# Rescheduling of the adaptive-modulation epilogue, the y transposes of the last chunk, and the evacuation and weight prefetch of the dense stream under attention

A Trainium2 kernel in Tile, reviewed for correctness before it was run.

## The reference

~~~python
import math
import jax, jax.numpy as jnp
from jax import lax
import numpy as np
D_MODEL = 1024
BATCH = 1
SEQ = 1024
DEPTH = 1
SSD_D_INNER = 1024
SSD_HEAD_DIM = 64
SSD_HEADS = SSD_D_INNER // SSD_HEAD_DIM
SSD_GROUPS = 2
SSD_D_STATE = 128
SSD_CONV = 4
SSD_CHUNK = 128
SSD_CONV_DIM = SSD_D_INNER + 2 * SSD_GROUPS * SSD_D_STATE
SSD_NORM_EPS = 1e-5
DA_HEADS = 8
DA_HEAD_DIM = 64
DA_WIDTH = DA_HEADS * 2 * DA_HEAD_DIM
ROPE_THETA = 500000.0
ROPE_DIM = DA_HEAD_DIM // 4
Q_BLOCK = 128
SUBLN_EPS = 1e-5
D_FF = 2816
FFN_CONV = 3
N_BRANCH = 2
NORM_EPS = 1e-6
IN_SPLITS = (
    SSD_D_INNER,
    SSD_D_INNER + SSD_CONV_DIM,
    SSD_D_INNER + SSD_CONV_DIM + SSD_HEADS,
    SSD_D_INNER + SSD_CONV_DIM + SSD_HEADS + DA_WIDTH,
    SSD_D_INNER + SSD_CONV_DIM + SSD_HEADS + 2 * DA_WIDTH,
    SSD_D_INNER + SSD_CONV_DIM + SSD_HEADS + 3 * DA_WIDTH,
)
IN_WIDTH = SSD_D_INNER + SSD_CONV_DIM + SSD_HEADS + 3 * DA_WIDTH + N_BRANCH * D_MODEL
kernel_name = 'hybrid_ssd_diffattn_gated_convffn'
def rms_norm(x, w, eps=NORM_EPS):
    xf = x.astype(jnp.float32)
    y = xf * lax.rsqrt(jnp.mean(xf * xf, axis=-1, keepdims=True) + eps)
    return (y * w.astype(jnp.float32)).astype(x.dtype)
def causal_dwconv(x, w, b):
    k, ch = w.shape
    y = lax.conv_general_dilated(x, w[:, None, :].astype(x.dtype), window_strides=(1,),
                                 padding=[(k - 1, 0)], dimension_numbers=('NWC', 'WIO', 'NWC'),
                                 feature_group_count=ch)
    return y + b.astype(x.dtype)
def rope_tables(seq):
    pos = jnp.arange(seq, dtype=jnp.float32)
    inv_freq = jnp.power(ROPE_THETA, -jnp.arange(0, ROPE_DIM, 2, dtype=jnp.float32) / ROPE_DIM)
    ang = pos[:, None] * inv_freq[None, :]
    return jnp.cos(ang), jnp.sin(ang)
def partial_rope(t, cos, sin):
    half = ROPE_DIM // 2
    r1 = t[..., :half].astype(jnp.float32)
    r2 = t[..., half:ROPE_DIM].astype(jnp.float32)
    cs, sn = cos[None, :, None, :], sin[None, :, None, :]
    rot = jnp.concatenate([r1 * cs - r2 * sn, r1 * sn + r2 * cs], axis=-1).astype(t.dtype)
    return jnp.concatenate([rot, t[..., ROPE_DIM:]], axis=-1)
def ssd_chunked(xs, dt, a, bm, cm):
    bsz, seq, nh, hp = xs.shape
    g, n = bm.shape[2], bm.shape[3]
    r = nh // g
    nc, l = seq // SSD_CHUNK, SSD_CHUNK
    xd = (xs.astype(jnp.float32) * dt[..., None]).reshape(bsz, nc, l, g, r, hp)
    la = (dt * a).reshape(bsz, nc, l, g, r)
    bc = bm.astype(jnp.float32).reshape(bsz, nc, l, g, n)
    cc = cm.astype(jnp.float32).reshape(bsz, nc, l, g, n)
    a_cum = jnp.cumsum(la, axis=2)
    seg = a_cum[:, :, :, None] - a_cum[:, :, None, :]
    causal = jnp.tril(jnp.ones((l, l), dtype=bool))[:, :, None, None]
    decay = jnp.exp(jnp.where(causal, seg, -jnp.inf))
    cb = jnp.einsum('bclgn,bcsgn->bclsg', cc, bc)
    y_diag = jnp.einsum('bclsgr,bcsgrp->bclgrp', cb[..., None] * decay, xd)
    decay_to_end = jnp.exp(a_cum[:, :, -1:] - a_cum)
    states = jnp.einsum('bclgn,bclgrp->bcgrpn', bc, xd * decay_to_end[..., None])
    chunk_decay = jnp.exp(a_cum[:, :, -1])
    def step(carry, inp):
        st, dec = inp
        return carry * dec[..., None, None] + st, carry
    init = jnp.zeros((bsz, g, r, hp, n), jnp.float32)
    _, prev = lax.scan(step, init, (jnp.swapaxes(states, 0, 1), jnp.swapaxes(chunk_decay, 0, 1)))
    prev = jnp.swapaxes(prev, 0, 1)
    y_off = jnp.einsum('bclgn,bcgrpn->bclgrp', cc, prev) * jnp.exp(a_cum)[..., None]
    return (y_diag + y_off).reshape(bsz, seq, nh, hp)
def ssd_branch(z, xbc, dt_raw, conv_w, conv_b, dt_bias, a_log, d_skip, norm_w):
    bsz, seq, _ = z.shape
    xbc = jax.nn.silu(causal_dwconv(xbc, conv_w, conv_b))
    xs, bm, cm = jnp.split(xbc, [SSD_D_INNER, SSD_D_INNER + SSD_GROUPS * SSD_D_STATE], axis=-1)
    xs = xs.reshape(bsz, seq, SSD_HEADS, SSD_HEAD_DIM)
    bm = bm.reshape(bsz, seq, SSD_GROUPS, SSD_D_STATE)
    cm = cm.reshape(bsz, seq, SSD_GROUPS, SSD_D_STATE)
    dt = jax.nn.softplus(dt_raw.astype(jnp.float32) + dt_bias.astype(jnp.float32))
    a = -jnp.exp(a_log.astype(jnp.float32))
    y = ssd_chunked(xs, dt, a, bm, cm)
    y = y + d_skip.astype(jnp.float32)[:, None] * xs.astype(jnp.float32)
    y = y.reshape(bsz, seq, SSD_D_INNER) * jax.nn.silu(z.astype(jnp.float32))
    yg = y.reshape(bsz, seq, SSD_GROUPS, SSD_D_INNER // SSD_GROUPS)
    yg = yg * lax.rsqrt(jnp.mean(yg * yg, axis=-1, keepdims=True) + SSD_NORM_EPS)
    return (yg.reshape(bsz, seq, SSD_D_INNER) * norm_w.astype(jnp.float32)).astype(z.dtype)
def diff_attention_branch(q, k, v, lq1, lk1, lq2, lk2, subln_w, cos, sin, lam_init):
    bsz, seq, _ = q.shape
    q = partial_rope(q.reshape(bsz, seq, 2 * DA_HEADS, DA_HEAD_DIM), cos, sin).transpose(0, 2, 1, 3)
    k = partial_rope(k.reshape(bsz, seq, 2 * DA_HEADS, DA_HEAD_DIM), cos, sin).transpose(0, 2, 1, 3)
    v = v.reshape(bsz, seq, DA_HEADS, 2 * DA_HEAD_DIM).transpose(0, 2, 1, 3)
    f32 = jnp.float32
    lam = (jnp.exp(jnp.sum(lq1.astype(f32) * lk1.astype(f32)))
           - jnp.exp(jnp.sum(lq2.astype(f32) * lk2.astype(f32))) + lam_init)
    scale = DA_HEAD_DIM ** -0.5
    outs = []
    for i in range(seq // Q_BLOCK):
        q0, q1 = i * Q_BLOCK, (i + 1) * Q_BLOCK
        s = jnp.einsum('bhqd,bhkd->bhqk', q[:, :, q0:q1], k[:, :, :q1]).astype(f32) * scale
        mask = jnp.arange(q1)[None, :] <= jnp.arange(q0, q1)[:, None]
        p = jax.nn.softmax(jnp.where(mask, s, -jnp.inf), axis=-1)
        p = p.reshape(bsz, DA_HEADS, 2, Q_BLOCK, q1)
        attn = (p[:, :, 0] - lam * p[:, :, 1]).astype(v.dtype)
        outs.append(jnp.einsum('bhqk,bhkd->bhqd', attn, v[:, :, :q1]))
    o = jnp.concatenate(outs, axis=2)
    o = rms_norm(o, subln_w, eps=SUBLN_EPS) * (1.0 - lam_init)
    return o.transpose(0, 2, 1, 3).reshape(bsz, seq, DA_WIDTH)
def setup_inputs(seed: int = 0) -> dict:
    key = jax.random.key(seed)
    ks = jax.random.split(key, 32)
    nrm = lambda k, shape, s: jax.random.normal(k, shape, jnp.float32) * s
    L = DEPTH
    dt0 = jnp.exp(jax.random.uniform(ks[7], (L, SSD_HEADS)) * (math.log(0.1) - math.log(0.001)) + math.log(0.001))
    return {
        'x': nrm(ks[0], (BATCH, SEQ, D_MODEL), 1.0),
        'c': nrm(ks[1], (BATCH, D_MODEL), 1.0),
        'w_ada': nrm(ks[2], (L, D_MODEL, 6 * D_MODEL), D_MODEL ** -0.5),
        'b_ada': nrm(ks[3], (L, 6 * D_MODEL), 0.02),
        'pre_norm1_w': 1.0 + nrm(ks[4], (L, D_MODEL), 0.05),
        'w_in': nrm(ks[5], (L, D_MODEL, IN_WIDTH), D_MODEL ** -0.5),
        'conv_ssd_w': nrm(ks[6], (L, SSD_CONV, SSD_CONV_DIM), SSD_CONV ** -0.5),
        'conv_ssd_b': nrm(ks[8], (L, SSD_CONV_DIM), 0.02),
        'dt_bias': dt0 + jnp.log(-jnp.expm1(-dt0)),
        'a_log': jnp.log(jax.random.uniform(ks[9], (L, SSD_HEADS), jnp.float32, 1.0, 16.0)),
        'd_skip': 1.0 + nrm(ks[10], (L, SSD_HEADS), 0.1),
        'ssd_norm_w': 1.0 + nrm(ks[11], (L, SSD_D_INNER), 0.05),
        'w_ssd_o': nrm(ks[12], (L, SSD_D_INNER, D_MODEL), SSD_D_INNER ** -0.5),
        'lambda_q1': nrm(ks[13], (L, DA_HEAD_DIM), 0.1),
        'lambda_k1': nrm(ks[14], (L, DA_HEAD_DIM), 0.1),
        'lambda_q2': nrm(ks[15], (L, DA_HEAD_DIM), 0.1),
        'lambda_k2': nrm(ks[16], (L, DA_HEAD_DIM), 0.1),
        'subln_w': 1.0 + nrm(ks[17], (L, 2 * DA_HEAD_DIM), 0.05),
        'w_attn_o': nrm(ks[18], (L, DA_WIDTH, D_MODEL), DA_WIDTH ** -0.5),
        'w_out': nrm(ks[19], (L, D_MODEL, D_MODEL), D_MODEL ** -0.5),
        'post_norm1_w': 1.0 + nrm(ks[20], (L, D_MODEL), 0.05),
        'pre_norm2_w': 1.0 + nrm(ks[21], (L, D_MODEL), 0.05),
        'w_up': nrm(ks[22], (L, D_MODEL, 2 * D_FF), D_MODEL ** -0.5),
        'conv_ffn_w': nrm(ks[23], (L, FFN_CONV, 2 * D_FF), FFN_CONV ** -0.5),
        'conv_ffn_b': nrm(ks[24], (L, 2 * D_FF), 0.02),
        'w_down': nrm(ks[25], (L, D_FF, D_MODEL), D_FF ** -0.5),
        'post_norm2_w': 1.0 + nrm(ks[26], (L, D_MODEL), 0.05),
    }
def reference(x, c, w_ada, b_ada, pre_norm1_w, w_in, conv_ssd_w, conv_ssd_b, dt_bias, a_log,
              d_skip, ssd_norm_w, w_ssd_o, lambda_q1, lambda_k1, lambda_q2, lambda_k2, subln_w,
              w_attn_o, w_out, post_norm1_w, pre_norm2_w, w_up, conv_ffn_w, conv_ffn_b, w_down,
              post_norm2_w):
    bsz, seq, _ = x.shape
    cos, sin = rope_tables(seq)
    for layer in range(DEPTH):
        lam_init = 0.8 - 0.6 * math.exp(-0.3 * layer)
        mod = jax.nn.silu(c) @ w_ada[layer] + b_ada[layer]
        sh1, sc1, g1, sh2, sc2, g2 = [m[:, None, :] for m in jnp.split(mod, 6, axis=-1)]
        h = rms_norm(x, pre_norm1_w[layer]) * (1.0 + sc1) + sh1
        proj = h @ w_in[layer]
        z, xbc, dt_raw, q, k, v, gates = jnp.split(proj, IN_SPLITS, axis=-1)
        y_ssd = ssd_branch(z, xbc, dt_raw, conv_ssd_w[layer], conv_ssd_b[layer], dt_bias[layer],
                           a_log[layer], d_skip[layer], ssd_norm_w[layer])
        y_att = diff_attention_branch(q, k, v, lambda_q1[layer], lambda_k1[layer], lambda_q2[layer],
                                      lambda_k2[layer], subln_w[layer], cos, sin, lam_init)
        gate_ssd, gate_att = jnp.split(jax.nn.sigmoid(gates), N_BRANCH, axis=-1)
        merged = gate_ssd * (y_ssd @ w_ssd_o[layer]) + gate_att * (y_att @ w_attn_o[layer])
        mix = merged @ w_out[layer]
        x = x + g1 * rms_norm(mix, post_norm1_w[layer])
        h2 = rms_norm(x, pre_norm2_w[layer]) * (1.0 + sc2) + sh2
        u = causal_dwconv(h2 @ w_up[layer], conv_ffn_w[layer], conv_ffn_b[layer])
        u_gate, u_val = jnp.split(u, 2, axis=-1)
        f = (jax.nn.gelu(u_gate, approximate=True) * u_val) @ w_down[layer]
        x = x + g2 * rms_norm(f, post_norm2_w[layer])
    return x
_drawn_inputs = setup_inputs
def setup_inputs(seed=0):
    import zlib
    import numpy as np
    out = dict(_drawn_inputs(seed))
    spreads = {}
    factors = {'conv_ssd_b': 7.216,
     'd_skip': 3.251,
     'lambda_q1': 5.786,
     'lambda_k1': 8.0,
     'lambda_q2': 5.696,
     'lambda_k2': 7.999,
     'subln_w': 3.504,
     'conv_ffn_b': 5.576}
    for name, (base, spread) in spreads.items():
        noise = np.random.default_rng([zlib.crc32(name.encode()), seed]).standard_normal(out[name].shape)
        drawn = base * np.exp(spread * noise) if base else spread * noise
        out[name] = __import__('jax').numpy.asarray(drawn.astype(out[name].dtype))
    for name, factor in factors.items():
        out[name] = (out[name] * factor).astype(out[name].dtype)
    return out
~~~

## The kernel before

This version passed the check below.

Parts that the change does not touch are left out, as marked.

~~~python
import math
from collections import deque
from contextlib import ExitStack
import numpy as np
import concourse.bass as bass
import concourse.tile as tile
from concourse import mybir
from concourse._compat import with_exitstack
F32 = mybir.dt.float32
F32R = mybir.dt.float32r
AF = mybir.ActivationFunctionType
ALU = mybir.AluOpType
AX = mybir.AxisListType
P = 128
D = 1024
S = 1024
HALF = 512
KD = D // P
NH = 16
NFF = 22
NSLOT = 43
WARM1, WARM2, WARM3 = 10, 14, 8
LAM_INIT = 0.8 - 0.6 * math.exp(-0.3 * 0)
NEG = -1.0e30
V_B1S, V_B1C, V_PN1, V_CW, V_CB, V_SUB, V_FW, V_FB = 0, 8, 16, 24, 72, 84, 85, 217
V_BA, V_PN2, V_PO1, V_PO2 = 261, 293, 301, 309
NVEC = 317
R_DTB, R_AL, R_DS, R_LAM = 0, 16, 32, 48
NROW = 48 + 256
class Slots:
# ... lines 31 to 34 left out
    def get(self, name, dtype=F32, shape=(P, D)):
        k = self.free_list.pop(0)
        t = self.pool.tile(list(shape), dtype, tag=f"s{k}", name=name, bufs=1)
# ... lines 38 to 50 left out
def kernel_body(ctx: ExitStack, tc: tile.TileContext, a: dict, out: bass.AP, dbg=None):
    nc = tc.nc
    V, A, G, T, SP = nc.vector, nc.scalar, nc.gpsimd, nc.tensor, nc.sync
    cp = ctx.enter_context(tc.tile_pool(name="cp", bufs=1))
    wp = ctx.enter_context(tc.tile_pool(name="wp", bufs=1))
    sp = ctx.enter_context(tc.tile_pool(name="sp", bufs=1))
    pp = ctx.enter_context(tc.tile_pool(name="pp", bufs=1, space=bass.MemoryType.PSUM))
    dp = ctx.enter_context(tc.tile_pool(name="dp", bufs=1, space=bass.MemoryType.DRAM))
    SL = Slots(sp, NSLOT)
    def const(name, shape, dtype=F32):
        return cp.tile(shape, dtype, tag=name, name=name)
    pairs_of_banks = ExitStack()
    pmm = pairs_of_banks.enter_context(tc.tile_pool(name="pmm", bufs=1, space=bass.MemoryType.PSUM))
    def ps_mm(name):
        return pmm.tile([P, 2, HALF], F32, tag="mm", name=name, bufs=2)
    def ps_wa(name):
        return pp.tile([P, HALF], F32, tag="wa", name=name, bufs=2)
    def ps_wb(name):
        return pp.tile([P, HALF], F32, tag="wb", name=name, bufs=1)
    def ps_wc(name):
        return pp.tile([P, HALF], F32, tag="wc", name=name, bufs=1)
# ... lines 72 to 74 left out
    def load_block(ap, name):
        raw = wp.tile([P, KD, P], F32, tag="wraw", name=f"{name}_raw", bufs=3)
        SP.dma_start(raw.rearrange("p k c -> p (k c)"), ap)
        hi = wp.tile([P, KD, P], F32R, tag="whi", name=f"{name}_hi", bufs=4)
        lo = wp.tile([P, KD, P], F32R, tag="wlo", name=f"{name}_lo", bufs=4)
        split(hi, lo, raw)
        return hi, lo
    def load_moving(src, k0, nk, c0, w, name):
        raw = wp.tile([P, nk, w], F32, tag="wraw", name=f"{name}_raw", bufs=3)
        SP.dma_start(raw, src[k0 * P : (k0 + nk) * P, c0 : c0 + w].rearrange("(k p) c -> p k c", p=P))
        hi = wp.tile([P, nk, w], F32R, tag="whi", name=f"{name}_hi", bufs=4)
        lo = wp.tile([P, nk, w], F32R, tag="wlo", name=f"{name}_lo", bufs=4)
# ... lines 87 to 98 left out
    def dump(name, ap):
        if dbg is not None and name in dbg:
            SP.dma_start(dbg[name], ap)
    xts = [SL.get(f"xt{i}") for i in range(8)]
# ... lines 103 to 128 left out
    KH = KD // 2
# ... lines 130 to 179 left out
    NF = 4
    firsts = (("w_xbc", 0), ("w_xbc", 1), ("w_gate", 0), ("w_gate", 1))
    raw0 = [wp.tile([P, KD, P], F32, tag="wraw", name=f"wf{b}_raw", bufs=3) for b in range(3)] + [raw3]
    w0 = [[wp.tile([P, KD, P], F32R, tag=f"w{n}", name=f"wf{b}_{n}", bufs=4) for n in ("hi", "lo")] for b in range(NF)]
# ... lines 184 to 206 left out
    def gate_load(j):
        gw[j] = wp.tile([P, KD, P], F32, tag="wraw", name=f"wgs{j}_raw", bufs=3)
        SP.dma_start(gw[j].rearrange("p k c -> p (k c)"), a["w_gate"][j])
    def gate_split(j, own=False):
        if own:
            hi, lo = [SL.get(f"wgs{j}_{n}", F32R, (P, KD, P)) for n in ("hi", "lo")]
        else:
            hi, lo = [wp.tile([P, KD, P], F32R, tag=f"w{n}", name=f"wgs{j}_{n}", bufs=4) for n in ("hi", "lo")]
# ... lines 215 to 230 left out
    HX = {"b11": [hT[k][0] for k in range(KH)], "b21": [hT[k + KH][0] for k in range(KH)], "b22": [hT[k + KH][1] for k in range(KH)]}
    b12 = [hT[k][1] for k in range(KH)]
    qscale = {"w_q": 0.125, "w_k": 1.0}
    rows = const("rows", [P, NROW])
    tri = const("tri", [P, P])
# ... lines 236 to 238 left out
    zd = [dp.tile([P, D], F32, tag=f"zd{i}", name=f"zd{i}") for i in range(8)]
    vd = [dp.tile([P, D], F32, tag=f"vd{i}", name=f"vd{i}") for i in range(8)]
    ytd = dp.tile([P, 2 * KD, S], F32, tag="ytd", name="ytd")
    gsd = [dp.tile([P, S], F32, tag=f"gsd{j}", name=f"gsd{j}") for j in range(8)]
    gad = [dp.tile([P, S], F32, tag=f"gad{j}", name=f"gad{j}") for j in range(8)]
    msd = [dp.tile([P, S], F32, tag=f"msd{j}", name=f"msd{j}") for j in range(8)]
    atd = [dp.tile([P, S], F32, tag=f"atd{j}", name=f"atd{j}") for j in range(8)]
    x1d = [dp.tile([P, D], F32, tag=f"x1d{i}", name=f"x1d{i}") for i in range(8)]
    KF = NFF // 2
    gld = {n: dp.tile([P, KF, HALF], F32, tag=f"gld_{n}", name=f"gld_{n}") for n in ("a11", "a12", "a22")}
    gld |= {n: dp.tile([P, KF, 2, HALF], F32, tag=f"gld_{n}", name=f"gld_{n}") for n in ("s12", "s34")}
    wtd = [dp.tile([P, KF, 2, HALF], F32, tag=f"wtd_{i}", name=f"wtd_{i}") for i in range(2)]
    qd = dp.tile([2, P, 8, S], F32, tag="qd", name="qd")
    khd = dp.tile([2, 64, 8, S], F32, tag="khd", name="khd")
    kld = dp.tile([2, 64, 8, S], F32, tag="kld", name="kld")
    acd = dp.tile([2 * NH, S], F32, tag="acd", name="acd")
    rowd = [dp.tile([1, D], F32, tag=f"rowd{i}", name=f"rowd{i}") for i in range(2)]
    xcd = dp.tile([P, 8, KD, P], F32, tag="xcd", name="xcd")
    h12d = [dp.tile([P, S], F32, tag=f"h12d{k}", name=f"h12d{k}") for k in range(KH)]
    def store_qk(kind, b, hi, lo, tok=slice(0, S)):
# ... lines 259 to 265 left out
        pieces, r = [], 0
        while r < P:
            m, d0 = divmod((b - 2) * P + r, 48)
            n = min(48 - d0, P - r)
            pieces.append((m, 16 + d0, r, n))
            r += n
        for m, d0, r, n in pieces:
# ... lines 273 to 280 left out
    def fetch_z(c0, wdt, kp):
        raw = zraw[:, :, :wdt] if kp == 3 else wp.tile([P, 2, wdt], F32, tag="wraw", name=f"wz{c0}_{kp}_raw", bufs=3)
        SP.dma_start(raw, a["w_zdt"][2 * kp * P : (2 * kp + 2) * P, c0 : c0 + wdt].rearrange("(k p) c -> p k c", p=P))
        return raw
    def split_z(c0, wdt, kp, raw, own=None):
        if own is not None:
            hi, lo = [t[:, :, :wdt] for t in own]
            split(hi, lo, raw)
            return hi, lo
        hi = wp.tile([P, 2, wdt], F32R, tag="whi", name=f"wz{c0}_{kp}_hi", bufs=4)
        lo = wp.tile([P, 2, wdt], F32R, tag="wlo", name=f"wz{c0}_{kp}_lo", bufs=4)
# ... lines 292 to 295 left out
    def x_load():
        if not x_loads:
            return
        n, m = x_loads.pop(0)
        kind, i, j = pairs[m]
        src = {"gs": ("w_gate", "w_gate"), "xbc": ("w_xbc", "w_xbc"), "qk": ("w_q", "w_k"), "rope": ("w_q", "w_k")}[kind]["fv".index(n)]
        t = xw[n, m] = wp.tile([P, 2, KH, P], F32, tag="wraw", name=f"xw{n}{m}", bufs=3)
        SP.dma_start(t.rearrange("p h k c -> p (h k c)"), a[src][(i, j)["fv".index(n)]])
# ... lines 304 to 311 left out
    def x_split(m, p):
        i = 7 * m + p
        t = xhl[m, p] = wp.tile([P, 2, KH, P], F32R, tag=("whi", "wlo")[i % 2], name=f"xw{m}_{order[p][0]}", bufs=4)
# ... lines 315 to 329 left out
    def x_mms(m, p):
# ... lines 331 to 333 left out
        for k in range(KH):
            wh, wl = t[:, 0, k, :], t[:, 1, k, :]
            xh_, xl_ = HX[n][k][:, 0, :], HX[n][k][:, 1, :]
            T.matmul(o, wh, xh_, start=(k == 0 and first), stop=False, skip_group_check=not first)
            T.matmul(o, wh, xl_, start=False, stop=False, skip_group_check=not first)
            T.matmul(o, wl, xh_, start=False, stop=(k == KH - 1), skip_group_check=not first)
    n_ada, n_ald = 0, 0
    adac = const("adac", [P, 4 * KD])
# ... lines 342 to 362 left out
    def post(m, step):
# ... lines 364 to 370 left out
        elif kind == "rope":
            w_, d = ("w_q", "w_k")[n], step % 5
            sw = swt[n]
            if d == 0:
# ... lines 375 to 387 left out
        elif kind == "qk":
            w_ = ("w_q", "w_k")[n]
            if step % 4 == 0:
                hi = u_of[m, n] = SL.get(f"xqh{n}", F32R)
# ... lines 392 to 451 left out
    EN = mybir.EngineType
    with tc.manual_schedule(engines={EN.PE, EN.DVE, EN.Activation, EN.SP}):
# ... lines 454 to 649 left out
        pmx = singles.enter_context(tc.tile_pool(name="pmx", bufs=1, space=bass.MemoryType.PSUM))
        def ps_x(i, name):
            return pmx.tile([P, HALF], F32, tag=f"x{i}", name=name, bufs=1)
        for m, (kind, *_) in enumerate(pairs):
            last = m == len(pairs) - 1
            cg, cv = cgv[m % 2]
            x_, z_ = (0, 2) if m % 2 else (1, 3)
# ... lines 657 to 659 left out
            for p in range(7):
# ... lines 661 to 691 left out
                else:
                    V.tensor_tensor(cg[:, HALF:], bank["Y"], ev_[:, 1, :], op=ALU.add)
                    x_sum(m + 1, 1)
                    x_ahead(m, 9)
                for st in (conv_at[m > 0] if before == "xbc" else steps_at[before]).get(p, ()):
                    post(m - 1, st)
                if m > 1 and pairs[m - 2][0] == "rope" and p < 3:
                    post(m - 2, 7 + p)
# ... lines 700 to 711 left out
                if (m, p) in ((9, 4), (10, 3)):
                    wdr.append([SL.get(f"wdr{len(wdr)}{j}", F32, (P, 2, HALF)) for j in range(2)])
                if (m, p) in ((9, 4), (9, 5), (10, 3), (10, 4)):
                    down_load(*divmod(((9, 4), (9, 5), (10, 3), (10, 4)).index((m, p)), 2))
                if p in {10: (3, 4, 5, 6)}.get(m, (0, 3, 6) if m > 10 else ()):
                    next(sums_dn)
                if last:
                    SL.put(*HX[order[p][0]]) if order[p][0][0] == "t" else None
                    if p == 4:
# ... lines 721 to 728 left out
                    for _ in range(max(0, p - 4)):
                        wz.append(split_z(*thirds[0], len(wz), z_raw.pop(0)))
        m = len(pairs) - 1
        A.copy(cgv[m % 2][1][:, :HALF], xbank[m]["X"])
# ... lines 733 to 745 left out
    CH = 8 * NH
# ... lines 747 to 809 left out
    def fetch_v(vh, kp):
        raw = zraw if (vh, kp) == (0, 3) else wp.tile([P, 2, HALF], F32, tag="wraw", name=f"wv{vh}_{kp}_raw", bufs=3)
        SP.dma_start(raw, a["w_v"][2 * kp * P : (2 * kp + 2) * P, vh * HALF : (vh + 1) * HALF].rearrange("(k p) c -> p k c", p=P))
        return raw
    def split_v(vh, kp, raw, own=None):
        if own is not None:
            hi, lo = own
        else:
            hi = wp.tile([P, 2, HALF], F32R, tag="whi", name=f"wv{vh}_{kp}_hi", bufs=4)
            lo = wp.tile([P, 2, HALF], F32R, tag="wlo", name=f"wv{vh}_{kp}_lo", bufs=4)
        wv[vh, kp] = hi, lo
        A.activation(hi, raw, AF.Copy)
        low = lambda: V.tensor_tensor(lo, raw, hi.bitcast(F32), op=ALU.subtract)
        if vh == 0:
            low()
        return low
    v_raw, v_low = [], []
    dec = None
    def ada_end():
        vcol = lambda v0: vec[:, v0 : v0 + KD]
        V.scalar_tensor_tensor(a2c, a2c, 1.0, vcol(V_PN2), op0=ALU.add, op1=ALU.mult)
        V.scalar_tensor_tensor(gcol[:, :KD], adac[:, :KD], 0.5, vcol(V_PO1), op0=ALU.mult, op1=ALU.mult)
        V.tensor_tensor(gcol[:, KD:], adac[:, 3 * KD :], vcol(V_PO2), op=ALU.mult)
        pr = ps_wb("adat")
        T.transpose(pr[: 2 * KD, :P], gcol, ident)
        V.tensor_copy(growt[: 2 * KD, :], pr[: 2 * KD, :P])
        for n in range(2):
            SP.dma_start(rowd[n].rearrange("o (k p) -> (o k) p", p=P), growt[n * KD : (n + 1) * KD, :])
    last_pair = len(pairs) - 1
    with tc.manual_schedule(engines={EN.PE, EN.DVE, EN.Activation, EN.SP}):
        for t_, (c0, wdt) in enumerate(thirds):
            if t_ == 0:
                wz.append(split_z(c0, wdt, 3, z_raw.pop(0)))
            else:
                wz = wz_next
            for i in range(8):
                nz = 8 * t_ + i
                ps = (ps_x((0, 2, 3, 1)[nz % 4], f"z{c0}_{i}") if nz < 22 else ps_wa(f"z{c0}_{i}"))[:, :wdt]
                half, q = divmod(i, 4)
                tsl = slice(q * P, (q + 1) * P)
# ... lines 850 to 856 left out
                if t_ < 2 and i == 7:
                    for kp in range(1, 4):
                        wz_next.append(split_z(*thirds[t_ + 1], kp, z_raw.pop(0)))
                lo = 0
                if t_ == 0:
# ... lines 862 to 873 left out
                elif t_ == 1 and i == 6:
                    assert next(dec, None) is None
                    decays_b()
                elif t_ == 2 and i == 1:
                    decays_c()
                elif t_ == 2 and i == 3:
                    decays_d()
                if nz < 8:
                    post(last_pair, nz)
                if nz == 2:
                    ada_end()
                if nz == 8:
                    SL.put(*cgv[last_pair % 2])
                for _ in range(2 if nz in (8, 10, 12, 14) else 1):
                    next(sums_dn)
                if nz in (18, 19):
                    if nz == 18:
                        xch = [SL.get(f"xch{i}", F32, (P, KD, P)) for i in range(2)]
                    SP.dma_start(xch[nz - 18], xcd[:, nz - 18])
                if nz in (16, 17):
                    v_raw += [fetch_v(0, kp) for kp in range(2 * (nz - 16), 2 * (nz - 16) + 2)]
                if nz == 20:
                    split_v(0, 0, v_raw.pop(0), zown)
                if nz == 23:
                    for kp in range(1, 4):
                        split_v(0, kp, v_raw.pop(0))
    assert n_ada == 32
    assert next(sums_dn, None) is None
    SL.put(*ev, zraw, *wdr[0], *wdr[1])
    singles.close()
    pairs_of_banks = ExitStack()
    pmm = pairs_of_banks.enter_context(tc.tile_pool(name="pmm2", bufs=1, space=bass.MemoryType.PSUM))
    BT, CT = [xbcT[8], xbcT[9]], [xbcT[10], xbcT[11]]
    vev = SL.get("vev", F32, (P, 2, HALF))
    SL.put(hi_t)
    GW = HALF
    RH = NH // 2
# ... lines 911 to 914 left out
    M = [SL.get(f"M{g}", F32, (P, RH, P)) for g in range(2)]
# ... lines 916 to 920 left out
    bc64 = lambda t: t[:, :, None].broadcast_to([P, RH, 64])
    bg, finished = deque(), set()
    def later(tag, *fs):
        for n, f_ in enumerate(fs):
            bg.append((tag if n == len(fs) - 1 else None, f_))
    def run_bg(n):
        for _ in range(min(n, len(bg))):
            tag, f_ = bg.popleft()
            f_()
            finished.add(tag)
    def need(tag):
        while tag not in finished:
            run_bg(1)
    def v_stream():
        for vh in range(2):
            for i in range(8):
# ... lines 937 to 939 left out
                for k in range(KD):
# ... lines 941 to 945 left out
                    if (vh == 0 and i == 7 and k > 1) or (vh == 1 and i == 0 and k < 2):
                        if k % 2 == 0:
                            v_low.append(split_v(1, (k // 2 - 1) % 4, v_raw.pop(0)))
                        else:
                            v_low.pop()()
                            if k == 3:
                                v_raw.append(fetch_v(1, 3))
                    if k < KD - 1:
                        yield
# ... lines 955 to 971 left out
    def chunk_in(u):
        c, g, tok, hs, gs, y = at_(u)
        if c >= 3 and g == 0:
            need(("y", c - 3))
        pm = ps_mm(f"px{c}_{g}")
        px, pc = pm[:, 0, :], pm[:, 1, :]
# ... lines 978 to 1032 left out
    def chunk_norm(c):
# ... lines 1034 to 1054 left out
        )
    yst = [SL.get(f"yst{i}", F32R, (P, KD, P)) for i in range(2)]
    nwr = SL.get("nwr")
    SP.dma_start(nwr, a["snw"].broadcast_to([P, D]))
    V.tensor_scalar(nwr, nwr, 0.5, None, op0=ALU.mult)
    def turn_y(c, g):
        ps = ps_wb(f"ytr{c}_{g}")
        for q in range(4):
            T.transpose(ps[:, q * P : (q + 1) * P], yt[c % 3][:, (4 * g + q) * P : (4 * g + q + 1) * P], ident)
        st = yst[g]
        p4 = ps.rearrange("p (k t) -> p k t", t=P)
        s4 = st.rearrange("p (k n) t -> p k n t", n=2)
        A.activation(s4[:, :, 0, :], p4, AF.Copy)
        V.tensor_tensor(s4[:, :, 1, :], p4, s4[:, :, 0, :].bitcast(F32), op=ALU.subtract)
        SP.dma_start(ytd[:, 8 * g : 8 * g + 8, c * P : (c + 1) * P], st.bitcast(F32))
    blocks = [(kind, b) for b in range(4, 8) for kind in ("w_q", "w_k")] + [("w_ssd_o", j) for j in range(8)]
    emitted = {"scores": 0, "values": 0}
    raws, splits = {}, {}
    def fetch(n):
        if n < len(blocks):
            kind, j = blocks[n]
            raws[n] = wp.tile([P, KD, P], F32, tag="wraw", name=f"{kind}{j}_raw", bufs=3)
            SP.dma_start(raws[n].rearrange("p k c -> p (k c)"), a[kind][j])
    def split_later(n):
# ... lines 1079 to 1082 left out
        hi = wp.tile([P, KD, P], F32R, tag="whi", name=f"{kind}{j}_hi", bufs=4)
        lo = wp.tile([P, KD, P], F32R, tag="wlo", name=f"{kind}{j}_lo", bufs=4)
# ... lines 1085 to 1096 left out
    with tc.manual_schedule(engines={EN.PE, EN.DVE, EN.Activation, EN.SP}):
# ... lines 1098 to 1114 left out
        for u in range(16):
# ... lines 1116 to 1127 left out
            if u == 15:
                SL.put(acT, xdd, xtk)
                qst, kst, klo = [[[SL.get(f"{n}0_{s}", F32R) for s in range(2)]] for n in ("qst", "kst", "klo")]
                for s in range(2):
                    load_qk(s, qst[0][s], kst[0][s], klo[0][s])
                split_later(0)
                need(("w", 0))
            fill(3)
            if u == 15:
# ... lines 1137 to 1145 left out
            if u == 11:
                fetch(0)
                fetch(1)
            elif u == 14:
                SL.put(*xch)
        fill(16 * KD)
        run_bg(len(bg))
        turn_y(6, 1)
    SL.put(*BT, *CT, *prev, tt, sm1, sm2, xd, *M, zt, yt[2], vev)
    yT = [[None] * 2 for _ in range(KD)]
    vt = [SL.get(f"vt{i}", F32, (P, 8, P)) for i in range(2)]
    thl = [[SL.get(f"tq{n}{i}", F32R) for n in ("hi", "lo")] for i in range(2)]
    pt_ = [[SL.get(f"p{b}_{s}") for s in range(2)] for b in range(2)]
    aTs = [SL.get(f"aT{i}", F32, (P, 2, 4, P)) for i in range(1)]
    osb = SL.get("osb", F32, (P, 2, 4, P))
    ssum = const("ssum", [P, 2, 2])
    nmx = const("nmx", [P, 2, 2])
    rsm = const("rsm", [P, 2, 4, 2])
    coef = const("coef", [P, 2])
    sso = const("sso", [P, 4])
    sqt = const("sqt", [P, 4])
    def low_part(kind, b, half, ps, hi, lo):
        def f_():
            V.scalar_tensor_tensor(lo, ps, qscale[kind], hi.bitcast(F32), op0=ALU.mult, op1=ALU.subtract)
            store_qk(kind, b, hi, lo, slice(half * HALF, (half + 1) * HALF))
        bg.appendleft((("low", kind, b, half), f_))
    nb = len(blocks)
    units = [(n, h) for n in range(4) for h in range(2)] + [(n, h) for h in range(2) for n in (4, 5, 6, 7)]
    units += [(n, h) for h in range(2) for n in (8, 9, 10)] + [(n, h) for n in range(11, nb) for h in range(2)]
    gths, mouts = [], []
    def load_gate(j):
        if j < KD:
            SP.dma_start(gths[j % 3], gsd[j])
    def load_yT(k, half):
        SL.put(hT[k][half])
        yT[k][half] = new_hl(f"yT{k}_{half}")
        SP.dma_start(yT[k][half].bitcast(F32), ytd[:, 2 * k : 2 * k + 2, half * HALF : (half + 1) * HALF])
    def gated(j, half, ps):
        def f_():
            hsl = slice(half * HALF, (half + 1) * HALF)
            V.scalar_tensor_tensor(mouts[j % 3][:, hsl], gths[j % 3][:, hsl], 1.0, ps, op0=ALU.add, op1=ALU.mult)
            if half == 1:
                SP.dma_start(msd[j], mouts[j % 3])
                load_gate(j + 3)
        bg.appendleft((("gated", j, half), f_))
    def dense_stream():
        for i, (n, half) in enumerate(units):
            kind, j = blocks[n]
            if half == 0:
                fetch(n + 2)
                need(("w", n))
                if n != 7:
                    split_later(n + 1)
            if (n, half) == (5, 1):
                split_later(8)
            if (n, half) == (8, 0):
                need(("low", "w_k", 7, 1))
                SL.put(*thl[0], *thl[1])
                gths.extend(SL.get(f"gth{i}") for i in range(3))
                mouts.extend(SL.get(f"mout{i}") for i in range(3))
                for g_ in range(3):
                    load_gate(g_)
            w = splits[n]
            ps = ps_wa(f"{kind}p{j}_{half}")
            right = yT if kind == "w_ssd_o" else hT
            for k in range(KD):
# ... lines 1212 to 1220 left out
                if k < KD - 1:
                    yield
            if kind == "w_ssd_o":
                gated(j, half, ps)
            else:
                hi, lo = [t[:, i % 2 * HALF : (i % 2 + 1) * HALF] for t in thl[i // 2 % 2]]
                A.activation(hi, ps, AF.Copy, scale=qscale[kind])
                low_part(kind, j, half, ps, hi, lo)
            yield
    def load_heads(j):
        b = j % 2
        last = 2 + ((j + 1) * 96 - 1) // P
        if last > 3:
            need(("low", "w_k", last, 1))
        assert emitted["scores"] >= 8 * (j - 1) and emitted["values"] >= 8 * (j - 1)
        if j > 0:
            for s in range(2):
                load_qk(2 * j + s, qst[b][s], kst[b][s], klo[b][s])
        for kt in range(8):
            SP.dma_start(vt[b][:, kt, :], vd[kt][:, j * P : (j + 1) * P])
    stream = dense_stream()
    def fill(n):
        for _ in range(n):
            next(stream, None)
    items = [(j, i) for j in range(8) for i in range(8)]
    def scores(t, behind=None):
# ... lines 1247 to 1257 left out
        if L <= HALF:
            sc = ps_mm(f"sc{j}_{i}")
            for s in range(2):
                mms(sc[:, s, :], s)
            if behind is not None:
                behind()
            V.tensor_tensor(sc[:, :, dsl], sc[:, :, dsl], maskneg[:, None, :].broadcast_to([P, 2, P]), op=ALU.add)
# ... lines 1265 to 1267 left out
        for s in range(2):
            mms(scs[s], s)
        if behind is not None:
            behind()
        for s in range(2):
# ... lines 1273 to 1278 left out
    def probs(t, sc, n_bg):
        i = items[t][1]
        L, bq = (i + 1) * P, i % 2
        pr = pt_[bq]
        if L > HALF:
            A.activation(pr[1][:, :L], sc[:, :L], AF.Exp, bias=nmx[:, bq, 1:2], accum_out=ssum[:, bq, 1:2])
        else:
            for s in range(2):
                A.activation(pr[s][:, :L], sc[:, s, :L], AF.Exp, bias=nmx[:, bq, s : s + 1], accum_out=ssum[:, bq, s : s + 1])
        run_bg(n_bg)
        rs = rsm[:, i // 4, i % 4, :]
        V.reciprocal(rs, ssum[:, bq, :])
        V.scalar_tensor_tensor(coef[:, bq : bq + 1], ssum[:, bq, 0:1], nlam, rs[:, 1:2], op0=ALU.mult, op1=ALU.mult)
        V.scalar_tensor_tensor(pr[0][:, :L], pr[1][:, :L], coef[:, bq : bq + 1], pr[0][:, :L], op0=ALU.mult, op1=ALU.add)
    def transposes(t, k0):
        j, i = items[t]
        nk = min(4, i + 1 - k0)
        ptr = ps_wb(f"at{j}_{i}_{k0}")
        at = aTs[0][:, (k0 // 4 + i) % 2]
# ... lines 1298 to 1311 left out
    def norm_o(j, grp):
# ... lines 1313 to 1321 left out
        def second():
            V.tensor_tensor(sqt, sqt, r0, op=ALU.mult)
            V.tensor_tensor(ob, ob, sqt[:, :, None].broadcast_to([P, 4, P]), op=ALU.mult)
        bg.extendleft([(("norm", j, grp), second), (None, lambda: None), (None, first), (None, lambda: None), (None, squares)])
    def out_o(j, grp):
        need(("norm", j, grp))
        ptr = ps_wb(f"ot{j}_{grp}")
        for qi in range(4):
# ... lines 1330 to 1351 left out
    def att_split():
        nonlocal n_att
        if n_att < len(parts):
            k, half = parts[n_att]
            st = stg[n_att // 2 % 2][:, n_att % 2, :]
            oT[k][half] = new_hl(f"oT{k}_{half}")
            split(oT[k][half][:, 0, :], oT[k][half][:, 1, :], st)
            n_att += 1
            att_in()
    raw_ao, w_ao = {}, {}
    def fetch_ao(j):
        if j < KD:
            raw_ao[j] = wp.tile([P, KD, P], F32, tag="wraw", name=f"wao{j}_raw", bufs=3)
            SP.dma_start(raw_ao[j].rearrange("p k c -> p (k c)"), a["w_attn_o"][j])
    def split_ao(j):
        if j < KD:
            hi, lo = w_ao[j] = [wp.tile([P, KD, P], F32R, tag=f"w{n}", name=f"wao{j}_{n}", bufs=4) for n in ("hi", "lo")]
            split(hi, lo, raw_ao.pop(j))
    NFIRST, NLAST = 12, 20
    nfill = sum(2 * KD for _ in blocks) - NFIRST - NLAST
    share = [6, 4, 4, 4, 5, 4, 5, 4]
    load_heads(0)
    done = 0
    with tc.manual_schedule(engines={EN.PE, EN.DVE, EN.Activation, EN.Pool}):
        for n in range(NFIRST - 6):
            fill(1)
            run_bg(2)
            if n == 3:
                turn_y(7, 0)
                turn_y(7, 1)
        SL.put(*yst, nwr, yt[0], yt[1])
        for t, n in ((qst, "qst"), (kst, "kst"), (klo, "klo")):
            t.append([SL.get(f"{n}1_{s}", F32R) for s in range(2)])
        probs(0, scores(0), 0)
        fill(6)
        pend = None
        for t, (j, i) in enumerate(items):
            quota = (j * sum(share) + sum(share[: i + 1])) * nfill // (8 * sum(share)) - done
            done += quota
            f1 = quota // 2
# ... lines 1392 to 1407 left out
            fill(f2)
            if i % 4 == 2 and pend is not None:
                out_o(*pend)
            if i >= 4:
# ... lines 1412 to 1432 left out
        for n in range(NLAST):
            if n == 11:
                out_o(*pend)
            if n == 1:
                fetch_ao(0)
            fill(1)
            run_bg(1)
            if n % 2 == 1 and n < 19:
                att_split()
            if n == 13:
                split_ao(0)
        run_bg(len(bg))
        assert n_att == len(parts)
        SL.put(osb, *stg, *gths, *mouts)
        for k in range(KD):
            SL.put(*yT[k])
        mT = [[None] * 2 for _ in range(KD)]
        wo = [[None] * 4 for _ in range(2)]
        fbs = [h * KF + k for k in range(KF) for h in range(2)]
        wsd = [[dp.tile([P, 2, HALF], F32, tag=f"wsd{m}_{i}", name=f"wsd{m}_{i}") for i in range(2)] for m in range(3)]
        def early_load(m):
            ra, rb = [SL.get(f"ws{m}_{i}", F32, (P, 2, HALF)) for i in range(2)]
# ... lines 1455 to 1470 left out
        fetch_ao(1)
        ws_raw, wo_raw = deque(), deque()
        def wo_load(kp):
            if kp < 4:
                wo_raw.append(SL.get(f"wo1_{kp}_raw", F32, (P, 2, HALF)))
                SP.dma_start(wo_raw[-1], a["w_out"][2 * kp * P : (2 * kp + 2) * P, HALF:].rearrange("(k p) c -> p k c", p=P))
        for j in range(KD):
# ... lines 1478 to 1484 left out
            if j < 3:
                ws_raw.append(early_load(j))
            if 0 < j < 4:
                early_sums(j - 1, *ws_raw.popleft())
            if j == 3:
                wo_load(0)
                wo_load(1)
            elif j > 3:
                kp = j - 4
                wo[1][kp] = (new_hl(f"wo1_{kp}_hi"), new_hl(f"wo1_{kp}_lo"))
                raw = wo_raw.popleft()
                split(*wo[1][kp], raw)
                SL.put(raw)
# ... lines 1498 to 1513 left out
    pm = ctx.enter_context(tc.tile_pool(name="pm", bufs=1, space=bass.MemoryType.PSUM))
    def ps_m(i, name):
        return pm.tile([P, HALF], F32, tag=f"m{i}", name=name, bufs=1)
    HB = {n: [None] * KH for n in ("b11", "b21", "t2", "t1", "t3", "b22", "t4")}
    order = (("b11", "X"), ("b21", "Z"), ("t2", "X"), ("t1", "Y"), ("t3", "X"), ("b22", "Y"), ("t4", "X"))
    NPAIR = len(fbs)
# ... lines 1520 to 1524 left out
    def w_load(n=1):
        nonlocal n_load
        for _ in range(n):
# ... lines 1528 to 1531 left out
            t = wt[kind, m] = wp.tile([P, 2, KH, P], F32, tag="wraw", name=f"wu{kind}{m}", bufs=3)
# ... lines 1533 to 1550 left out
    def w_high(m, p):
# ... lines 1552 to 1555 left out
        if i < 2:
            t = sp.tile([P, 2, KH, P], F32R, tag=f"s{SL.of[id(hls[i])][0]}", name=name, bufs=1)
        else:
            t = wp.tile([P, 2, KH, P], F32R, tag=("whi", "wlo")[i % 2], name=name, bufs=4)
# ... lines 1560 to 1574 left out
    def up_mms(m, p, ks=range(KH), end=KH - 1):
# ... lines 1576 to 1578 left out
        for k in ks:
            wh, wl = t[:, 0, k, :], t[:, 1, k, :]
            xh_, xl_ = HB[n][k][:, 0, :], HB[n][k][:, 1, :]
            T.matmul(out_, wh, xh_, start=(k == 0 and first), stop=False, skip_group_check=not first)
            T.matmul(out_, wh, xl_, start=False, stop=False, skip_group_check=not first)
            T.matmul(out_, wl, xh_, start=False, stop=(k == end), skip_group_check=not first)
    def up_banks(m, x_, z_):
        banks[m] = {"X": ps_m(x_, f"upx{m}"), "Z": ps_m(z_, f"upz{m}")}
# ... lines 1587 to 1677 left out
    def high(n, k, src):
        A.activation(HB[n][k][:, 0, :], part(src, k), AF.Copy)
    def low(n, k, src):
        V.tensor_tensor(HB[n][k][:, 1, :], part(src, k), HB[n][k][:, 0, :].bitcast(F32), op=ALU.subtract)
    def both(p, ks, end=KH - 1):
# ... lines 1683 to 1691 left out
    with tc.manual_schedule(engines={EN.PE, EN.DVE, EN.Activation, EN.Pool}):
# ... lines 1693 to 1774 left out
        turn(2)
        low("t2", 0, tbs)
        both(2, [0])
        low("t2", 1, tbs)
        turn(3)
        SL.put(*xr[4:])
# ... lines 1781 to 1785 left out
        minus_b11(3)
        low("t2", 2, tbs)
        both(2, [2])
        high("t1", 0, r1s)
        t2_sum(3)
        low("t2", 3, tbs)
        both(2, [3])
        def t3_sum(k):
            V.tensor_tensor(part(hb1, k), part(tbs, k), part(hb1, k), op=ALU.subtract)
        for k in range(1, KH):
            high("t1", k, r1s)
        low("t1", 0, r1s)
        for k in range(1, KH):
            low("t1", k, r1s)
            t3_sum(k - 1)
        t3_sum(3)
# ... lines 1802 to 1816 left out
        for k in range(KH):
            low("t3", k, hb1)
            both(4, [k])
        for m in range(2):
# ... lines 1821 to 1830 left out
        for k in range(KH):
            low("b22", k, c22)
            both(5, [k])
        for m in range(2):
# ... lines 1835 to 1853 left out
        for k in range(KH):
            low("t4", k, hb2)
        for m in range(2):
            up_mms(m, 6)
# ... lines 1858 to 1870 left out
        KP = (KF + 1) // 2
# ... lines 1872 to 1874 left out
        def left_part(p, kp):
# ... lines 1876 to 1878 left out
            nk = min(2, KF - 2 * kp)
            st = gst[n_st % 2]
            n_st += 1
            if gop[p % 2][kp] is None:
# ... lines 1883 to 1885 left out
            src = gld[n] if n[0] == "a" else gld["s12" if n in ("s1", "s2") else "s34"][:, :, 1 - int(n[1]) % 2, :]
            SP.dma_start(st[:, :nk], src[:, 2 * kp : 2 * kp + nk, :])
            split(hi[:, :nk], lo[:, :nk], st[:, :nk])
        def right_part(p, kp):
            n = downs[p][1]
# ... lines 1891 to 1894 left out
            raw = wp.tile([P, 2, HALF], F32, tag="wraw", name=f"wd{n}_{kp}_raw", bufs=3)
# ... lines 1896 to 1898 left out
            hi = wp.tile([P, 2, HALF], F32R, tag="whi", name=f"wd{n}_{kp}_hi", bufs=4)
            lo = wp.tile([P, 2, HALF], F32R, tag="wlo", name=f"wd{n}_{kp}_lo", bufs=4)
            split(hi[:, :nk], lo[:, :nk], raw[:, :nk])
            return hi, lo
        def down_mms(p, kp, q):
# ... lines 1904 to 1908 left out
            for kk in range(min(2, KF - 2 * kp)):
                k = 2 * kp + kk
                wh, wl = wd[kp][0][:, kk, :], wd[kp][1][:, kk, :]
                T.matmul(o, gh[:, kk, tsl], wh, start=(k == 0 and not more), stop=False, skip_group_check=more)
                T.matmul(o, gh[:, kk, tsl], wl, start=False, stop=False, skip_group_check=more)
                T.matmul(o, gl[:, kk, tsl], wh, start=False, stop=(k == KF - 1), skip_group_check=more)
# ... lines 1915 to 1924 left out
        for m in range(6, NPAIR, 2):
            for i in range(4):
                convs.setdefault((m + (i == 3), (4 + i) % 7), []).append((up_gsum, m - 1, i))
        early = [(up_conv, 0, i) for i in range(2, 5)] + [(up_conv, 1, i) for i in range(4)]
        early = [[x_] for x_ in early] + [[(up_conv, 1, 4)], [(up_gsum, 1, 0), (up_gsum, 1, 1)], [(up_gsum, 1, 2), (up_gsum, 1, 3)], []]
# ... lines 1930 to 1933 left out
        early += [[(up_conv, 6, i)] for i in range(1, 5)]
        assert len(early) == 39
        for n, x_ in enumerate(early):
            convs[2 + (n + 3) // 7, (n + 3) % 7] = x_
        for m in range(2, NPAIR):
# ... lines 1939 to 1942 left out
            for p in range(2 if m == 2 else 0, 7):
# ... lines 1944 to 1972 left out
                else:
                    V.tensor_tensor(cg[:, HALF:], bank["Y"], ev_of(m, 1), op=ALU.add)
                    w_sum(m + 1, 1)
                    w_ahead(m, 9)
                for f_, *x_ in todo:
                    f_(*x_)
                if m == NPAIR - 1:
                    SL.put(*HB[order[p][0]])
# ... lines 1981 to 1992 left out
        for kp in range(KP):
            for q in range(4):
# ... lines 1995 to 1999 left out
                elif q == 2:
                    if kp < KP - 1:
                        left_part(1, kp)
                    for f_, *x_ in rest[kp]:
                        f_(*x_)
        left_part(1, KP - 1)
    es = [SL.get(f"es{i}", F32, (P, 2, HALF)) for i in range(4)]
# ... lines 2007 to 2025 left out
    for p, (ln, rn, bk) in enumerate(downs):
        bank = dbank[bk]
        last = p == len(downs) - 1
        if p > 0:
            wd = {}
            n_k = KP - 3 if last else KP
            sched = [(kp, q) for kp in range(n_k) for q in range(4)] + [(kp, q) for q in range(4) for kp in range(n_k, KP)]
            for kp, q in sched:
                if kp not in wd:
                    wd[kp] = right_part(p, kp)
                    left_part(p + 1, kp)
# ... lines 2037 to 2057 left out
def host_arrays(i):
# ... lines 2059 to 2078 left out
    ropc = np.tile(np.repeat(cs, 8, axis=0), (2, 1))
    rops = np.concatenate([np.repeat(-sn, 8, axis=0), np.repeat(sn, 8, axis=0)])
    return {
# ... lines 2082 to 2091 left out
        "w_q": blocks(q[:, rot_first]),
        "w_k": blocks(k[:, rot_first]),
        "w_v": np.ascontiguousarray(v),
        "w_gate": blocks(gates),
# ... lines 2096 to 2107 left out
def kernel(**inputs):
# ... lines 2109 to 2112 left out
    aps = {n[3:]: nc.dram_tensor(n, v.shape, mybir.dt.from_np(v.dtype), kind="ExternalInput").ap() for n, v in arrays.items()}
    out = nc.dram_tensor("out_0_dram", (1024, 1024), F32, kind="ExternalOutput").ap()
# ... lines 2115 to 2119 left out
~~~

## The change

The change smooths DVE and PE load around the attention phase. The modulation epilogue is split, so its vector arithmetic runs early and its PE transpose later. The last chunk's y transposes get their own two staging slots. Weight fetches and splits of the dense stream follow explicit per-unit tables. PSUM evacuations of dense units move from the general background queue to a `lows` queue, drained at a fixed place in each `probs`, where DVE waits for the exponentials.

~~~diff
--- before.py
+++ after.py
@@ -829,8 +829,9 @@
         vcol = lambda v0: vec[:, v0 : v0 + KD]
         V.scalar_tensor_tensor(a2c, a2c, 1.0, vcol(V_PN2), op0=ALU.add, op1=ALU.mult)
         V.scalar_tensor_tensor(gcol[:, :KD], adac[:, :KD], 0.5, vcol(V_PO1), op0=ALU.mult, op1=ALU.mult)
         V.tensor_tensor(gcol[:, KD:], adac[:, 3 * KD :], vcol(V_PO2), op=ALU.mult)
+    def ada_turn():
         pr = ps_wb("adat")
         T.transpose(pr[: 2 * KD, :P], gcol, ident)
         V.tensor_copy(growt[: 2 * KD, :], pr[: 2 * KD, :P])
         for n in range(2):
@@ -879,10 +880,12 @@
                 elif t_ == 2 and i == 3:
                     decays_d()
                 if nz < 8:
                     post(last_pair, nz)
-                if nz == 2:
+                if nz == 1:
                     ada_end()
+                elif nz == 9:
+                    ada_turn()
                 if nz == 8:
                     SL.put(*cgv[last_pair % 2])
                 for _ in range(2 if nz in (8, 10, 12, 14) else 1):
                     next(sums_dn)
@@ -1060,9 +1063,9 @@
     def turn_y(c, g):
         ps = ps_wb(f"ytr{c}_{g}")
         for q in range(4):
             T.transpose(ps[:, q * P : (q + 1) * P], yt[c % 3][:, (4 * g + q) * P : (4 * g + q + 1) * P], ident)
-        st = yst[g]
+        st = yst[2 * (c == 7) + g]
         p4 = ps.rearrange("p (k t) -> p k t", t=P)
         s4 = st.rearrange("p (k n) t -> p k n t", n=2)
         A.activation(s4[:, :, 0, :], p4, AF.Copy)
         V.tensor_tensor(s4[:, :, 1, :], p4, s4[:, :, 0, :].bitcast(F32), op=ALU.subtract)
@@ -1151,8 +1154,9 @@
         fill(16 * KD)
         run_bg(len(bg))
         turn_y(6, 1)
     SL.put(*BT, *CT, *prev, tt, sm1, sm2, xd, *M, zt, yt[2], vev)
+    yst += [SL.get(f"yst{i}", F32R, (P, KD, P)) for i in (2, 3)]
     yT = [[None] * 2 for _ in range(KD)]
     vt = [SL.get(f"vt{i}", F32, (P, 8, P)) for i in range(2)]
     thl = [[SL.get(f"tq{n}{i}", F32R) for n in ("hi", "lo")] for i in range(2)]
     pt_ = [[SL.get(f"p{b}_{s}") for s in range(2)] for b in range(2)]
@@ -1167,13 +1171,16 @@
     def low_part(kind, b, half, ps, hi, lo):
         def f_():
             V.scalar_tensor_tensor(lo, ps, qscale[kind], hi.bitcast(F32), op0=ALU.mult, op1=ALU.subtract)
             store_qk(kind, b, hi, lo, slice(half * HALF, (half + 1) * HALF))
-        bg.appendleft((("low", kind, b, half), f_))
+            finished.add(("low", kind, b, half))
+        lows.append(f_)
     nb = len(blocks)
     units = [(n, h) for n in range(4) for h in range(2)] + [(n, h) for h in range(2) for n in (4, 5, 6, 7)]
     units += [(n, h) for h in range(2) for n in (8, 9, 10)] + [(n, h) for n in range(11, nb) for h in range(2)]
-    gths, mouts = [], []
+    split_at = {0: 1, 2: 2, 4: 3, 6: 4, 7: 5, 8: 6, 9: 7, 13: 8, 14: 9, 15: 10, 16: 11, 20: 12, 22: 13, 24: 14, 26: 15}
+    fetch_at = {0: (2,), 2: (3,), 4: (4,), 6: (5, 6), 7: (7,), 9: (8,), 11: (9,), 13: (10,), 14: (11,), 17: (12,), 20: (13,), 22: (14,), 24: (15,)}
+    gths, mouts, lows = [], [], deque()
     def load_gate(j):
         if j < KD:
             SP.dma_start(gths[j % 3], gsd[j])
     def load_yT(k, half):
@@ -1186,21 +1193,19 @@
             V.scalar_tensor_tensor(mouts[j % 3][:, hsl], gths[j % 3][:, hsl], 1.0, ps, op0=ALU.add, op1=ALU.mult)
             if half == 1:
                 SP.dma_start(msd[j], mouts[j % 3])
                 load_gate(j + 3)
-        bg.appendleft((("gated", j, half), f_))
+        lows.append(f_)
     def dense_stream():
         for i, (n, half) in enumerate(units):
             kind, j = blocks[n]
-            if half == 0:
-                fetch(n + 2)
-                need(("w", n))
-                if n != 7:
-                    split_later(n + 1)
-            if (n, half) == (5, 1):
-                split_later(8)
+            for m in fetch_at.get(i, ()):
+                fetch(m)
+            need(("w", n))
+            if i in split_at:
+                split_later(split_at[i])
             if (n, half) == (8, 0):
-                need(("low", "w_k", 7, 1))
+                run_lows()
                 SL.put(*thl[0], *thl[1])
                 gths.extend(SL.get(f"gth{i}") for i in range(3))
                 mouts.extend(SL.get(f"mout{i}") for i in range(3))
                 for g_ in range(3):
@@ -1226,13 +1231,17 @@
                 hi, lo = [t[:, i % 2 * HALF : (i % 2 + 1) * HALF] for t in thl[i // 2 % 2]]
                 A.activation(hi, ps, AF.Copy, scale=qscale[kind])
                 low_part(kind, j, half, ps, hi, lo)
             yield
+    def run_lows():
+        while lows:
+            lows.popleft()()
     def load_heads(j):
         b = j % 2
         last = 2 + ((j + 1) * 96 - 1) // P
-        if last > 3:
-            need(("low", "w_k", last, 1))
+        if last > 3 and ("low", "w_k", last, 1) not in finished:
+            run_lows()
+            assert ("low", "w_k", last, 1) in finished
         assert emitted["scores"] >= 8 * (j - 1) and emitted["values"] >= 8 * (j - 1)
         if j > 0:
             for s in range(2):
                 load_qk(2 * j + s, qst[b][s], kst[b][s], klo[b][s])
@@ -1284,8 +1293,11 @@
             A.activation(pr[1][:, :L], sc[:, :L], AF.Exp, bias=nmx[:, bq, 1:2], accum_out=ssum[:, bq, 1:2])
         else:
             for s in range(2):
                 A.activation(pr[s][:, :L], sc[:, s, :L], AF.Exp, bias=nmx[:, bq, s : s + 1], accum_out=ssum[:, bq, s : s + 1])
+        if lows:
+            run_lows()
+            n_bg -= 1
         run_bg(n_bg)
         rs = rsm[:, i // 4, i % 4, :]
         V.reciprocal(rs, ssum[:, bq, :])
         V.scalar_tensor_tensor(coef[:, bq : bq + 1], ssum[:, bq, 0:1], nlam, rs[:, 1:2], op0=ALU.mult, op1=ALU.mult)
@@ -1368,9 +1380,9 @@
             hi, lo = w_ao[j] = [wp.tile([P, KD, P], F32R, tag=f"w{n}", name=f"wao{j}_{n}", bufs=4) for n in ("hi", "lo")]
             split(hi, lo, raw_ao.pop(j))
     NFIRST, NLAST = 12, 20
     nfill = sum(2 * KD for _ in blocks) - NFIRST - NLAST
-    share = [6, 4, 4, 4, 5, 4, 5, 4]
+    share = [5, 5, 4, 4, 5, 4, 5, 4]
     load_heads(0)
     done = 0
     with tc.manual_schedule(engines={EN.PE, EN.DVE, EN.Activation, EN.Pool}):
         for n in range(NFIRST - 6):
@@ -1441,8 +1453,9 @@
                 att_split()
             if n == 13:
                 split_ao(0)
         run_bg(len(bg))
+        run_lows()
         assert n_att == len(parts)
         SL.put(osb, *stg, *gths, *mouts)
         for k in range(KD):
             SL.put(*yT[k])
~~~

## The check

The check is the build for the chip, then a run in the instruction-level simulator with its race detector on. The run must end, and the outputs must be finite and agree with the reference within bounds. The ways it can end:

A. it passes
B. a data race: two accesses to the same memory (SBUF, PSUM or DRAM) that nothing orders, a PSUM bank conflict among them
C. a semaphore race: a wait that different increments can meet, or an increment or clear that is not ordered with a wait and can change what the wait sees
D. deadlock or hang: instructions wait on each other for ever, whether the build finds the cycle, the simulator stops, or the run times out
E. NaN or inf turns up in an output or on the way
F. wrong values: finite, but they differ from the reference by more than the check allows
G. a read of memory that was never written or still holds another tile's data, or an access out of bounds
H. the build refuses the kernel: no space, an operand or instruction that the hardware rules do not allow, or a check of the builder such as low-precision accumulation
I. the chip stops the program with an error

## The review, before the run

**Slots.** `SL.put(*BT, *CT, *prev, tt, sm1, sm2, xd, *M, zt, yt[2], vev)` frees 13 slots plus those of `prev`. The gets that follow are now yst 2, vt 2, thl 4, pt_ 4, aTs 1 and osb 1, which is 14. That fits whenever `prev` holds at least one tile. `SL.put(*yst, ...)` returns all four staging tiles after `turn_y(7, 1)`. Safe.

**turn_y.** Chunk 7 indexes `yst[2]` and `yst[3]`. It is called only at n == 3 of the later block, after the list has grown. Safe.

**Weight tables.** Every `need(("w", n))` has an earlier `split_later(n)`: w4 at unit 6 for unit 8, w7 at 9 for 11, w8 at 13 for 16, w15 at 26 for 30. Every split follows its fetch, for example 5 and 6 fetched at unit 6 and split at 7 and 8. With four `whi`/`wlo` buffers, split 8 comes at unit 13, after block 4's last use at unit 12. Split 12 (unit 20) follows block 8 (unit 19), and split 15 (unit 26) follows block 11 (unit 23). Safe.

**load_heads.** The assert on `emitted["values"]` puts `load_heads(j)` after at least 12 + 28(j-1) fills. Heads 2, 4, 5 and 6 need 32, 64, 112 and 128 fills and have at least 40, 96, 124 and 152. Safe.

**thl release.** `run_lows()` at unit 16 precedes `SL.put(*thl[0], *thl[1])`. Safe.

**ada.** Moving `ada_end` from nz 2 to nz 1 needs all 32 `adac` columns written by then. The writers are not shown. The `wb` bank at nz 9 may meet decay work. Small risks.

**PSUM bank `wa`, least trusted.** A dense unit holds one of two `wa` tiles until its queued closure reads `ps` on DVE. Previously these closures went to the front of `bg`, and the tail loop's `run_bg(1)` emitted them. Now only `run_lows` emits them. The tail loop `for n in range(NLAST)` has no such call; it comes after `run_bg(len(bg))`.

A unit takes 8 fills, so unit u ends at fill 8(u+1). The quota sums give:

- after t = 61: 279·224//288 = 217, so 229 fills with NFIRST
- after t = 62: 284·224//288 = 220, so 232 fills
- after t = 63: 224, so 236 fills

Unit 28 (`w_ssd_o` 6, half 0) therefore ends on the last fill of t = 62. The last `probs` is `probs(63)`, emitted in that same iteration, because `probs(0)` runs before the loop. If it stands before that last fill, the natural order for a pipeline that starts with `scores(t + 1)`, nothing drains unit 28 until after the tail.

Then:

- Unit 29 ends at fill 240 (n = 3). Both `wa` tiles are held.
- Unit 30 starts at n = 4. Its first matmul waits for `gated(6, 0)`, which follows the whole tail in DVE order.
- `out_o(*pend)` at n = 11 puts its PE transposes behind unit 30.
- `assert n_att == len(parts)` means every `att_split` is emitted by the end of the loop. The split of the last head's second half needs the transposes of that `out_o`, and it precedes `gated(6, 0)` on DVE.

So PE waits for DVE, and DVE waits for a PE result queued behind the blocked matmul. `manual_schedule` lists both PE and DVE, so neither can be reordered out of the cycle.

If `probs(63)` instead follows the last fill of t = 62, unit 28 is drained. Unit 31, starting at n = 12 after `out_o`, then only waits for `gated(6, 1)`. That is a stall without a cycle. The lines that settle the order are not shown.

**Numerics.** The arithmetic of each closure is unchanged. Tile still tracks the RAW on `qd`, `khd`, `kld` and `msd`.

A 31%, B 2%, C 1%, D 55%, E 1%, F 3%, G 3%, H 3%, I 1%.

Forecast: D

## The result

The version deadlocked.

~~~text
DeadlockException: Deadlock detected!
Tile ws0_0_8820 (needed by I-8822, InstDMACopy from kernel.py::1469) is waiting for a slot of tag 's23' of pool 'sp' (bufs=1); all of that tag's slots are held by stg0_8277.
Tile ws1_1_8892 (needed by I-8894, InstDMACopy from kernel.py::1469) is waiting for a slot of tag 's33' of pool 'sp' (bufs=1); all of that tag's slots are held by mout0_7166.
Tile ws2_0_8970 (needed by I-8972, InstDMACopy from kernel.py::1469) is waiting for a slot of tag 's29' of pool 'sp' (bufs=1); all of that tag's slots are held by yT0_0_6725.
Tile ws2_1_8971 (needed by I-8973, InstDMACopy from kernel.py::1469) is waiting for a slot of tag 's13' of pool 'sp' (bufs=1); all of that tag's slots are held by yT0_1_7193.
Tile wo1_0_raw_9057 (needed by I-9058, InstDMACopy from kernel.py::1489) is waiting for a slot of tag 's24' of pool 'sp' (bufs=1); all of that tag's slots are held by yT2_0_6826.
Tile wo1_1_raw_9059 (needed by I-9060, InstDMACopy from kernel.py::1489) is waiting for a slot of tag 's6' of pool 'sp' (bufs=1); all of that tag's slots are held by yT2_1_7278.
Tile wo1_2_raw_9132 (needed by I-9133, InstDMACopy from kernel.py::1489) is waiting for a slot of tag 's12' of pool 'sp' (bufs=1); all of that tag's slots are held by yT5_0_7040.
Tile wo1_3_raw_9205 (needed by I-9206, InstDMACopy from kernel.py::1489) is waiting for a slot of tag 's21' of pool 'sp' (bufs=1); all of that tag's slots are held by yT7_1_7509.
Tile ws0_1_8821 (needed by I-8823, InstDMACopy from kernel.py::1469) is waiting for a slot of tag 's5' of pool 'sp' (bufs=1); all of that tag's slots are held by stg1_8278.
Tile xr2_9408 (needed by I-9535, InstDMACopy from kernel.py::1636) is waiting for a slot of tag 's1' of pool 'sp' (bufs=1); all of that tag's slots are held by oT0_0_8358.
Tile xr4_9665 (needed by I-9669, InstDMACopy from kernel.py::1636) is waiting for a slot of tag 's34' of pool 'sp' (bufs=1); all of that tag's slots are held by oT2_0_8406.
Tile wao3_raw_8889 (needed by I-8890, InstDMACopy from kernel.py::1377) is waiting for a slot of tag 'wraw' of pool 'wp' (bufs=3); all of that tag's slots are held by wao0_raw_8659, wao1_raw_8785, wao2_raw_8818.
Tile xr6_9667 (needed by I-9854, InstDMACopy from kernel.py::1636) is waiting for a slot of tag 's31' of pool 'sp' (bufs=1); all of that tag's slots are held by oT3_0_8451.
Tile w_ssd_op7_0_8682 (needed by I-8683, 
  line 2128, in kernel: with tile.TileContext(nc) as tc:
~~~

## The repair

A later version passed the same check. Against the failing version:

~~~diff
--- before.py
+++ after.py
@@ -1442,18 +1442,19 @@
             elif i % 4 == 2:
                 pend = None
         SL.put(*pt_[0], *qst[1], *kst[1], *klo[1], *pt_[1], vt[1], *aTs)
         for n in range(NLAST):
             if n == 11:
                 out_o(*pend)
             if n == 1:
                 fetch_ao(0)
             fill(1)
+            run_lows()
             run_bg(1)
             if n % 2 == 1 and n < 19:
                 att_split()
             if n == 13:
                 split_ao(0)
         run_bg(len(bg))
         run_lows()
         assert n_att == len(parts)
         SL.put(osb, *stg, *gths, *mouts)
~~~

## Why

The fault is a missing drain. The change moved the last reader of each dense unit's PSUM tile from `bg` to a new queue, by `lows.append(f_)` in `low_part` and `gated`. After that only `run_lows()` emits those readers. In the attention phase it is called from `probs`, from `load_heads` when needed, and once at unit (8, 0). The tail loop `for n in range(NLAST)` drains `bg` by `run_bg(1)` but has no `run_lows()`, and the remaining `run_lows()` stands after the loop.

The counts:

- A dense unit takes 8 fills, so unit u ends at fill 8(u+1).
- There are 12 fills before the item loop. After t = 62 the total is 12 + 284·224//288 = 232, and after t = 63 it is 236.
- Unit 28 (`w_ssd_o` block 6, half 0) ends at fill 232, in t = 62.
- Unit 29 ends at fill 240, at n = 3.
- Unit 30 starts at n = 4. Its tile is `ps_wa(f"{kind}p{j}_{half}")` with j = 7 and half 0, which is the `w_ssd_op7_0` of the last printed `Tile` line.

In code order the holders come first: the tiles of units 28 and 29 fill the two buffers of tag `wa`. Next comes the waiter, unit 30, at n = 4. At n = 11 `out_o(*pend)` puts transposes on PE. At n = 13 comes `split_ao(0)`. Only after the loop come `gated(6, 0)` and `gated(6, 1)`, the readers that would release the holders.

PE therefore stops at unit 30's first matmul, ahead of the transposes of `out_o`. The work of that `out_o` on ACT and DVE needs those transposes, and it is emitted before the final `run_lows()`. DVE cannot reach `gated(6, 0)`. PE and DVE are both in `manual_schedule`, so neither order can change.

The message fits at three points:

- `mout0` is still held, and its last user is j = 6, because `mouts[j % 3]` with j = 6 is index 0.
- `wao0_raw` is still held, so the split emitted at n = 13 has not finished reading it.
- `yT` tiles for both halves are still held, since units 30 and 31 have yet to read them.

The other printed waits, such as `ws0_0` on `stg0`, follow from the same stop.

The repair adds `run_lows()` after `fill(1)` in the tail. `gated(6, 0)` is now emitted at n = 0 and `gated(6, 1)` at n = 3, before unit 30 asks for a slot at n = 4. The readers of units 30 and 31 follow at n = 11 and n = 19. This is a cure: each reader again stands ahead of the matmul that reuses its bank, and the arithmetic is unchanged. The final `run_lows()` then finds nothing left.

The repair leaves the split of `ada_end`, the extra `yst` tiles, `split_at`, `fetch_at` and `share` as they were, so none of them needed changing. From the second entry on, the running sums of old and new `share` agree, so the counts above do not depend on it.

Not settled: the last `Tile` line is cut before it names tag and holders. Tag `wa` and units 28 and 29 come from the code. Which instruction DVE or ACT stopped at first is not printed. The place of `probs(63)` relative to the last fill of t = 62 is in lines left out. That unit 30 waits, and not unit 31, indicates that unit 28 was not drained there.

## On a chip

The program was never built, so nothing ran on a chip. If the same engine orders were issued with the matching waits, it would hang there too: the Trainium skill's page "TensorE: Matmul & The Clock Gate" says matmuls start and end in program order and that VectorE's queue is strict FIFO, so neither side could pass the other.

## The review in hindsight

The review was right in letter and mechanism. The deciding step was to ask who empties `lows` in each region: "Now only `run_lows` emits them. The tail loop `for n in range(NLAST)` has no such call; it comes after `run_bg(len(bg))`." Counting fills then put unit 30's start at n = 4, before `out_o` at n = 11, which turns a late drain into a cycle.

The forecast stayed at 55% because the cycle hung on whether `probs(63)` comes before the last fill of t = 62, in lines left out. The review gave both branches. With `probs(63)` behind the last fill of t = 62 the first waiter would be unit 31, and it would only stall. The tool names `w_ssd_op7_0`, which is unit 30, and so selects the branch in which unit 28 is not drained.

## What to carry to other kernels

When the code that frees a buffer moves to a new deferred queue, list every region that drained the old queue and check that each drains the new one, tails and epilogues above all. Then count which buffers are still held when the next allocation comes, and look at what each in-order engine has been given between that allocation and the drain. If the engine orders are fixed and the drain's engine must first wait, directly or through another engine, for something queued behind the blocked allocation, the build deadlocks. If it need not, this cycle is absent, but the stall remains and other cycles still have to be ruled out.
